# A change to a kernel

A Trainium2 kernel in Tile. Each change is traced through the code before it is run; then its result is given, and at the end why.

## The reference

~~~python
import numpy as np
def setup_inputs():
    batch, heads, seq, dim = (8, 12, 1024, 64)
    return {'Q': np.random.randn(batch, heads, seq, dim).astype(np.float32), 'K': np.random.randn(batch, heads, seq, dim).astype(np.float32), 'V': np.random.randn(batch, heads, seq, dim).astype(np.float32), 'stride': 64}
def reference(Q: np.ndarray, K: np.ndarray, V: np.ndarray, stride: int) -> np.ndarray:
    batch, heads, seq, dim = Q.shape
    scale = 1.0 / np.sqrt(dim)
    result = np.zeros_like(V)
    for i in range(seq):
        attend_positions = np.arange(0, seq, stride)
        q = Q[:, :, i:i + 1, :].copy()
        k = K[:, :, attend_positions, :].copy()
        v = V[:, :, attend_positions, :].copy()
        scores = np.einsum('bhqd,bhkd->bhqk', q, k) * scale
        weights = np.exp(scores - np.max(scores, axis=-1, keepdims=True))
        weights = weights / (np.sum(weights, axis=-1, keepdims=True) + 1e-10)
        result[:, :, i, :] = np.einsum('bhqk,bhkd->bhqd', weights, v)[:, :, 0, :]
    return result.astype(np.float32)
import numpy as _np_drawn
_drawn = setup_inputs
def setup_inputs():
    _np_drawn.random.seed(228257001)
    return _drawn()
~~~

## The kernel

This version passes the check below.

~~~python
import dataclasses
import math
from contextlib import ExitStack
import concourse.bass as bass
import concourse.tile as tile
from concourse import bass_utils, mybir
from concourse._compat import with_exitstack
FP32 = mybir.dt.float32
BF16 = mybir.dt.bfloat16
I16 = mybir.dt.int16
I32 = mybir.dt.int32
AF = mybir.ActivationFunctionType
ALU = mybir.AluOpType
def _ap_with(ap: bass.AP, new_ap, extra_offset: int = 0) -> bass.AP:
    return dataclasses.replace(
        ap, ap=[list(p) for p in new_ap], offset=ap.offset + extra_offset
    )
def _copy(nc, out: bass.AP, in_: bass.AP):
    sides = [
        mybir.BassSymbolicTensorAccessPattern(
            ap=side.ap, dtype=side.dtype, bass_ap=side,
            is_dma=True, for_custom_bir_dma=True,
        )
        for side in (in_, out)
    ]
    return nc.sync.add_instruction(
        mybir.InstDMACopy(
            name=nc.get_next_instruction_name(), engine=mybir.EngineType.SP,
            ins=sides[:1], outs=sides[1:], queue="qSPDynamicHW",
            mode="Copy",
        )
    )
class Program:
    ENGINES = ("PE", "DVE", "ACT", "POOL", "SP")
    def __init__(self, nc, tc):
        self.nc, self.tc, self.ops = nc, tc, []
        self.writer, self.readers = {}, {}
    def op(self, engine, fn, reads=(), writes=(), after=(), lane=None):
        i = len(self.ops)
        deps, own = set(after), set()
        for k in reads:
            deps.add(self.writer.get(k))
            own.add(self.writer.get(k))
        for k in writes:
            deps.update(self.readers.get(k, ()))
            deps.add(self.writer.get(k))
            own.add(self.writer.get(k))
        deps.discard(None)
        for k in reads:
            self.readers.setdefault(k, []).append(i)
        for k in writes:
            self.writer[k], self.readers[k] = i, []
        self.ops.append(dict(engine=engine, fn=fn, lane=lane or engine, deps=deps, own=own))
        return i
    def plan(self):
        known = {e: {} for e in self.ENGINES}
        before = {e: {} for e in self.ENGINES}
        signals = set()
        for i, o in enumerate(self.ops):
            e, waits = o["engine"], []
            for d in sorted(o["deps"], reverse=True):
                p = self.ops[d]
                if p["lane"] == e and (e == "PE" or d not in o["own"]):
                    continue
                if known[e].get(p["lane"], -1) >= d:
                    continue
                waits.append(d)
                for k, v in p["done"].items():
                    known[e][k] = max(known[e].get(k, -1), v)
            o["waits"] = waits
            signals.update(waits)
            done = dict(known[e])
            if o["lane"] == e:
                for k, v in before[e].items():
                    done[k] = max(done.get(k, -1), v)
                before[e] = done
            done[o["lane"]] = i
            o["done"] = done
        counts = {}
        for i, o in enumerate(self.ops):
            transfer = o["lane"] != o["engine"]
            o["step"] = 16 if transfer else int(i in signals)
            if o["step"]:
                counts[o["lane"]] = counts.get(o["lane"], 0) + o["step"]
            o["count"] = counts.get(o["lane"], 0)
        return counts
    def emit(self):
        nc = self.nc
        engines = {
            "PE": nc.tensor, "DVE": nc.vector, "ACT": nc.scalar,
            "POOL": nc.gpsimd, "SP": nc.sync,
        }
        counts = self.plan()
        sems = {lane: self.tc.alloc_semaphore(f"at_{lane}") for lane in counts}
        with self.tc.tile_critical(no_gpsimd_drain=True):
            for o in self.ops:
                for d in o["waits"]:
                    p = self.ops[d]
                    engines[o["engine"]].wait_ge(sems[p["lane"]], p["count"])
                r = o["fn"]()
                if o["step"]:
                    r.then_inc(sems[o["lane"]], o["step"])
            for lane, n in counts.items():
                if lane.startswith("out"):
                    nc.sync.wait_ge(sems[lane], n)
@with_exitstack
def kernel_body(
    ctx: ExitStack,
    tc: tile.TileContext,
    Q: bass.AP,
    K: bass.AP,
    V: bass.AP,
    stride: int,
    out: bass.AP,
):
    nc = tc.nc
    B, H, S, D = Q.shape
    NK = S // stride
    scale = 1.0 / math.sqrt(D)
    P = 128
    HG = 4
    NG = B * H // HG
    NC = NG // 2
    SD = S * D
    KW = P + NK
    assert B * H == NG * HG and S == 1024 and D == 64 and NK == 16
    QBUFS = 10
    OBUFS = 8
    sb = ctx.enter_context(tc.tile_pool(name="sb", bufs=1))
    ps = ctx.enter_context(tc.tile_pool(name="ps", bufs=1, space=bass.MemoryType.PSUM))
    k_raw = sb.tile([P, NC, D], FP32, name="k_raw")
    v_raw = sb.tile([P, NC, D], FP32, name="v_raw")
    qn = [sb.tile([P, 32 * D], FP32, name=f"qn{i}") for i in range(QBUFS)]
    out_sb = [sb.tile([P, 4, 8, D], FP32, name=f"out_sb{i}") for i in range(OBUFS)]
    qb = [sb.tile([P, 32 * D], BF16, name=f"qb{i}") for i in range(2)]
    qt = [sb.tile([P, 32 * D], BF16, name=f"qt{i}") for i in range(2)]
    rec = [sb.tile([P, 8, 4], FP32, name=f"rec{i}") for i in range(2)]
    w_all = sb.tile([P, 3, 8, P], BF16, name="w_all")
    v_all = sb.tile([P, 3, 4 * D + 4], BF16, name="v_all")
    w_bufs, v_bufs = [w_all[:, i] for i in range(3)], [v_all[:, i] for i in range(3)]
    k_t = sb.tile([P, NG, 2, KW], BF16, name="k_t")
    k_bf = sb.tile([P, NC, D], BF16, name="k_bf")
    k_r = sb.tile([P, NC, D], BF16, name="k_r")
    v_bf = sb.tile([P, NC, D], BF16, name="v_bf")
    v_rep = sb.tile([P, NC, 2, D], BF16, name="v_rep")
    identity = sb.tile([P, P], BF16, name="identity")
    perm_v = sb.tile([P, 2, 2, 2, 2, NK], BF16, name="perm_v")
    ahead4 = sb.tile([P, 4], I16, name="ahead4")
    slot4 = sb.tile([P, 4], I16, name="slot4")
    s_sel = sb.tile([P, 4], BF16, name="s_sel")
    mask = sb.tile([P, 4, D], BF16, name="mask")
    sc_ps = [ps.tile([P, 512], FP32, name=f"sc{i}") for i in range(2)]
    o_ps = [ps.tile([P, 3, 512], FP32, name=f"o{i}") for i in range(2)]
    prog = Program(nc, tc)
    op = prog.op
    sc_turn, o_turn, stored = [0], [0], {}
    def load(g):
        n = P if g < 2 else 32
        op("SP", lambda: _copy(
            nc, qn[g % QBUFS],
            _ap_with(Q, [[HG * SD // n, n], [1, HG * SD // n]], g * HG * SD),
        ), writes=[f"qn{g % QBUFS}"], lane=f"q{g % QBUFS}")
    kv_src = [[stride * D, P], [2 * HG * SD, NC], [1, D]]
    def load_rows(name, tile_, src):
        op("SP", lambda: nc.sync.dma_start(tile_, _ap_with(src, kv_src)),
           writes=[name], lane=name)
    load_rows("k_raw", k_raw, K)
    load(0)
    load_rows("v_raw", v_raw, V)
    for g in range(1, QBUFS):
        load(g)
    op("POOL", lambda: nc.gpsimd.iota(ahead4, pattern=[[-16, 4]], base=64, channel_multiplier=1),
       writes=["ahead4"])
    op("POOL", lambda: nc.gpsimd.memset(identity, 0.0), writes=["identity"])
    op("POOL", lambda: nc.gpsimd.affine_select(
        out=identity, in_=identity, compare_op=ALU.not_equal, fill=1.0, base=0,
        pattern=[[-1, P]], channel_multiplier=1,
    ), reads=["identity"], writes=["identity"])
    id_v = identity.rearrange("p (c b a k) -> p c b a k", c=2, b=2, a=2)
    for c in range(2):
        for a in range(2):
            op("POOL", lambda c=c, a=a: nc.gpsimd.tensor_copy(
                out=perm_v[:, c, a],
                in_=id_v[:, c, :, a].unsqueeze(2).to_broadcast([P, 2, 2, NK]),
            ), reads=["identity"], writes=[f"perm{c}{a}"])
    op("DVE", lambda: nc.vector.memset(k_t[:, 0:8], 0.0),
       writes=[f"k_t0{c}{s}" for c in range(2) for s in range(4)])
    op("DVE", lambda: nc.vector.memset(w_all, 0.0),
       writes=[f"w{i}{a}" for i in range(3) for a in range(2)])
    op("POOL", lambda: nc.gpsimd.memset(k_t[:, 8:NG], 0.0),
       writes=[f"k_t{m}{c}{s}" for m in (1, 2) for c in range(2) for s in range(4)])
    op("DVE", lambda: nc.vector.tensor_single_scalar(
        out=slot4, in_=ahead4, scalar=48, op=ALU.bitwise_and
    ), reads=["ahead4"], writes=["slot4"])
    op("DVE", lambda: nc.vector.tensor_single_scalar(
        out=s_sel, in_=slot4, scalar=0, op=ALU.is_equal
    ), reads=["slot4"], writes=["s_sel"])
    op("DVE", lambda: nc.vector.tensor_copy(
        out=v_all[:, :, 4 * D :], in_=s_sel.unsqueeze(1).to_broadcast([P, 3, 4])
    ), reads=["s_sel"], writes=["vs"])
    op("DVE", lambda: nc.vector.tensor_copy(
        out=mask, in_=s_sel.unsqueeze(2).to_broadcast([P, 4, D])
    ), reads=["s_sel"], writes=["mask"])
    def key_rows(m):
        part = slice(4 * m, 4 * m + 4)
        op("ACT", lambda: nc.scalar.copy(k_bf[:, part], k_raw[:, part]),
           reads=["k_raw"], writes=[f"k_bf{m}"])
        op("DVE", lambda: nc.vector.transpose(
            k_r[:, part].rearrange("p n d -> p (n d)").bitcast(I32),
            k_bf[:, part].rearrange("p n d -> p (n d)").bitcast(I32),
        ), reads=[f"k_bf{m}"], writes=[f"k_r{m}"])
    def keys(m, c):
        for s in range(4):
            src, dst, col = 32 * (2 * c + s % 2), 32 * (2 * (s % 2) + s // 2), NK + 32 * s
            e, fn = ("DVE", nc.vector.tensor_copy) if m == 0 and s >= 2 else ("ACT", nc.scalar.copy)
            op(e, lambda fn=fn, s=s, src=src, dst=dst, col=col: fn(
                k_t[dst : dst + 32, 8 * m + c : 8 * m + 8 : 2, :, col : col + NK],
                k_r[src : src + 32, 4 * m : 4 * m + 4].rearrange(
                    "p n (a k f) -> p a n f k", a=2, f=2
                )[:, s // 2],
            ), reads=[f"k_r{m}"], writes=[f"k_t{m}{c}{s}"])
    def sc_buf():
        sc_turn[0] += 1
        return sc_turn[0] % 2
    def value_rows(n):
        for c in range(2):
            b = sc_buf()
            vp = sc_ps[b][:, 0 : NC // 2 * D].rearrange("p (n d) -> p n d", d=D)
            op("PE", lambda vp=vp, c=c: nc.tensor.matmul(
                vp, lhsT=perm_v[:, c].rearrange("p a b e k -> p (a b e k)"),
                rhs=v_bf[:, 6 * n : 6 * n + 6], start=True, stop=True,
            ), reads=["v_bf"] + [f"perm{c}{a}" for a in range(2)],
               writes=[f"sc{b}0", f"sc{b}1"])
            op("DVE", lambda vp=vp, c=c: nc.vector.tensor_copy(
                out=v_rep[:, 6 * n : 6 * n + 6, c], in_=vp
            ), reads=[f"sc{b}0", f"sc{b}1"], writes=[f"v_rep{n}{c}"])
    def values(g):
        v = v_bufs[g % 3]
        op("POOL", lambda: nc.gpsimd.tensor_tensor(
            out=v[:, 0 : 4 * D].rearrange("p (s d) -> p s d", s=4), in0=mask,
            in1=v_rep[:, g // 2, g % 2].unsqueeze(1).to_broadcast([P, 4, D]),
            op=ALU.mult,
        ), reads=["mask", f"v_rep{g // 12}{g % 2}"], writes=[f"v{g % 3}"],
           after=[stored[g - OBUFS]] if g >= OBUFS else [])
    half = 16 * D
    def cast(g):
        q, b = qn[g % QBUFS], qb[g % 2]
        if g >= 4:
            e, fn = ("POOL", nc.gpsimd.tensor_copy) if g % 2 else ("ACT", nc.scalar.copy)
            op(e, lambda: fn(b, q), reads=[f"qn{g % QBUFS}"], writes=[f"qb{g % 2}0", f"qb{g % 2}1"])
            return
        op("POOL", lambda: nc.gpsimd.tensor_copy(out=b[:, 0:half], in_=q[:, 0:half]),
           reads=[f"qn{g % QBUFS}"], writes=[f"qb{g % 2}0"])
        op("ACT", lambda: nc.scalar.copy(b[:, half:], q[:, half:]),
           reads=[f"qn{g % QBUFS}"], writes=[f"qb{g % 2}1"])
    def transpose(g):
        op("DVE", lambda: nc.vector.transpose(qt[g % 2].bitcast(I32), qb[g % 2].bitcast(I32)),
           reads=[f"qb{g % 2}0", f"qb{g % 2}1"], writes=[f"qt{g % 2}"])
    def scores(g):
        s = sc_buf()
        sc, q, w = sc_ps[s], qt[g % 2], w_bufs[g % 3]
        for e in range(2):
            for f in range(2):
                op("PE", lambda e=e, f=f: nc.tensor.matmul(
                    sc, lhsT=k_t[:, g, f, NK * (1 - e) : NK * (1 - e) + P],
                    rhs=_ap_with(
                        q, [q.ap[0], [D, 8], [16 * D, 2], [2, 32]],
                        extra_offset=8 * D * e + f,
                    ),
                    start=e + f == 0, stop=e + f == 2,
                ), reads=[f"qt{g % 2}"] + [f"k_t{g // 8}{g % 2}{i}" for i in range(4)],
                   writes=[f"sc{s}0", f"sc{s}1"])
        for a in range(2):
            wa = w[64 * a : 64 * a + 64]
            op("ACT", lambda a=a, wa=wa: nc.scalar.activation(
                out=_ap_with(wa, [wa.ap[0], [P, 8], [1, 2], [2, 32]], extra_offset=64 * a),
                in_=sc[64 * a : 64 * a + 64].rearrange("p (t x q) -> p t x q", t=8, x=2),
                func=AF.Exp, bias=0.0, scale=scale,
            ), reads=[f"sc{s}{a}"], writes=[f"w{g % 3}{a}"])
    def outputs(g, c):
        i0, n = ((0, 3), (3, 2), (5, 3))[c]
        t = o_turn[0] % 2
        o_turn[0] += 1
        o_buf, o_key, to_key = o_ps[t], f"o{t}", f"out{g % OBUFS}{c}"
        w, v, slot = w_bufs[g % 3], v_bufs[g % 3], out_sb[g % OBUFS]
        for i in range(n):
            op("PE", lambda i=i: nc.tensor.matmul(
                o_buf[:, i, 0 : 4 * D + 4], lhsT=w[:, i0 + i], rhs=v, start=True, stop=True,
            ), reads=[f"w{g % 3}0", f"w{g % 3}1", f"v{g % 3}", "vs"], writes=[o_key])
        r = rec[g % 2][:, i0 : i0 + n]
        o = o_buf[:, 0:n, 0 : 4 * D].rearrange("p i (s d) -> p i s d", s=4)
        to = slot[:, :, i0 : i0 + n].rearrange("p s i d -> p i s d")
        by = r.unsqueeze(3).to_broadcast([P, n, 4, D])
        r_key = f"rec{g % 2}{c}"
        sums = op("DVE", lambda: nc.vector.reciprocal(r, o_buf[:, 0:n, 4 * D : 4 * D + 4]),
                  reads=[o_key], writes=[r_key])
        if c < 2:
            op("DVE", lambda: nc.vector.tensor_tensor(out=to, in0=o, in1=by, op=ALU.mult),
               reads=[o_key, r_key], writes=[to_key])
        else:
            op("ACT", lambda: nc.scalar.copy(to, o), reads=[o_key], writes=[to_key], after=[sums])
            op("POOL", lambda: nc.gpsimd.tensor_tensor(out=to, in0=to, in1=by, op=ALU.mult),
               reads=[to_key, r_key], writes=[to_key])
    def store(g):
        o = out_sb[g % OBUFS]
        stored[g] = op("SP", lambda: _copy(
            nc,
            _ap_with(out, [[16 * D, P], [2 * SD, 2], [1, 16 * D]], g * HG * SD),
            _ap_with(o, [o.ap[0], [1, 1], [1, 32 * D]]),
        ), reads=[f"out{g % OBUFS}{c}" for c in range(3)], lane=f"out{g % OBUFS}")
    key_rows(0)
    keys(0, 0)
    cast(0)
    transpose(0)
    keys(0, 1)
    scores(0)
    cast(1)
    op("DVE", lambda: nc.vector.tensor_copy(out=v_bf, in_=v_raw), reads=["v_raw"], writes=["v_bf"])
    value_rows(0)
    values(0)
    values(1)
    transpose(1)
    cast(2)
    def ahead(g):
        if g + 2 < NG:
            transpose(g + 2)
        if g + 1 < NG:
            scores(g + 1)
        if g + 2 < NG:
            values(g + 2)
        if g + 3 < NG:
            cast(g + 3)
    for g in range(NG):
        if g > 0:
            ahead(g)
        for c in range(3):
            outputs(g, c)
        if g == 0:
            ahead(g)
        if g in (1, 5):
            key_rows(g // 4 + 1)
        if g in (2, 3, 6, 7):
            keys(g // 4 + 1, g % 4 - 2)
        if g == 4:
            value_rows(1)
        store(g)
        if g + QBUFS < NG:
            load(g + QBUFS)
    prog.emit()
_INS = ['Q', 'K', 'V', 'stride']
_OUTS = [((8, 12, 1024, 64), 'float32')]
_NUMBERS = {'stride': 64}
def kernel(**inputs):
    import numpy as _np
    import concourse.bacc as _bacc
    import concourse.tile as _tile
    from concourse import mybir as _mybir
    from concourse.bass_utils import run_bass_kernel_spmd as _run
    nc = _bacc.Bacc("TRN2", target_bir_lowering=False, num_devices=1)
    arrays, args = {}, []
    for name in _INS:
        if name in _NUMBERS:
            args.append(_NUMBERS[name])
            continue
        a = _np.ascontiguousarray(inputs[name])
        if a.dtype.kind in "iu":
            a = a.astype(_np.int64)
        arrays[f"in_{name}_dram"] = a
        args.append(nc.dram_tensor(f"in_{name}_dram", a.shape, _mybir.dt.from_np(a.dtype), kind="ExternalInput").ap())
    for i, (shape, dtype) in enumerate(_OUTS):
        dt = _mybir.dt.from_np(_np.dtype(dtype))
        args.append(nc.dram_tensor(f"out_{i}_dram", shape, dt, kind="ExternalOutput").ap())
    with _tile.TileContext(nc) as tc:
        kernel_body(tc, *args)
    r = _run(nc, [arrays], core_ids=[0])
    got = tuple(r.results[0][f"out_{i}_dram"] for i in range(len(_OUTS)))
    return got[0]
~~~

## The check

Each version is built for the chip and then run in the instruction-level simulator with its race detector on. The run must end, and the outputs must be finite and agree with the reference within bounds. A version can fail by a data race, a semaphore race, a deadlock, NaN or inf, wrong values, a read of memory that it has not written, or a refusal by the build. The simulator fills memory that was never written with NaN and refuses most reads of bytes that still belong to an earlier tile. Tile gives a tile its slot at its first write; tiles of one tag take their slots in the order in which the code first writes them, while other ready work may be reordered; a deadlock over slots is found when the kernel is built.

## Change 1, to the kernel above

~~~diff
--- before.py
+++ after.py
@@ -35,7 +35,7 @@
     def __init__(self, nc, tc):
         self.nc, self.tc, self.ops = nc, tc, []
         self.writer, self.readers = {}, {}
-    def op(self, engine, fn, reads=(), writes=(), after=(), lane=None):
+    def op(self, engine, fn, reads=(), writes=(), after=(), lane=None, gate=None, gates=()):
         i = len(self.ops)
         deps, own = set(after), set()
         for k in reads:
@@ -50,23 +50,40 @@
             self.readers.setdefault(k, []).append(i)
         for k in writes:
             self.writer[k], self.readers[k] = i, []
-        self.ops.append(dict(engine=engine, fn=fn, lane=lane or engine, deps=deps, own=own))
+        self.ops.append(dict(
+            engine=engine, fn=fn, lane=lane or engine, deps=deps, own=own,
+            gate=gate, gates=gates,
+        ))
         return i
     def plan(self):
         known = {e: {} for e in self.ENGINES}
         before = {e: {} for e in self.ENGINES}
         signals = set()
+        carriers = {}
+        for i, o in enumerate(self.ops):
+            if o["gate"]:
+                carriers.setdefault(o["gate"], []).append(i)
+        def learn(e, d):
+            for k, v in self.ops[d]["done"].items():
+                known[e][k] = max(known[e].get(k, -1), v)
         for i, o in enumerate(self.ops):
             e, waits = o["engine"], []
+            if e == "PE":
+                for gate, n in o["gates"]:
+                    assert carriers[gate][n - 1] < i, (i, gate, n)
+                    learn(e, carriers[gate][n - 1])
             for d in sorted(o["deps"], reverse=True):
                 p = self.ops[d]
                 if p["lane"] == e and (e == "PE" or d not in o["own"]):
                     continue
                 if known[e].get(p["lane"], -1) >= d:
                     continue
+                assert e != "PE", ("PE needs more gates", i, d, p["lane"])
+                while self.ops[d]["gate"]:
+                    assert any(self.ops[j]["lane"] == p["lane"] for j in range(d + 1, i)), (i, o, d, p)
+                    d = next(j for j in range(d + 1, i) if self.ops[j]["lane"] == p["lane"])
                 waits.append(d)
-                for k, v in p["done"].items():
-                    known[e][k] = max(known[e].get(k, -1), v)
+                learn(e, d)
             o["waits"] = waits
             signals.update(waits)
             done = dict(known[e])
@@ -79,30 +96,39 @@
         counts = {}
         for i, o in enumerate(self.ops):
             transfer = o["lane"] != o["engine"]
-            o["step"] = 16 if transfer else int(i in signals)
+            o["step"] = 16 if transfer else int(i in signals or o["engine"] == "PE")
+            if o["gate"]:
+                assert not transfer and i not in signals
+                o["step"] = 0
             if o["step"]:
                 counts[o["lane"]] = counts.get(o["lane"], 0) + o["step"]
             o["count"] = counts.get(o["lane"], 0)
-        return counts
-    def emit(self):
+        return counts, list(carriers)
+    def emit(self, pe):
         nc = self.nc
         engines = {
             "PE": nc.tensor, "DVE": nc.vector, "ACT": nc.scalar,
             "POOL": nc.gpsimd, "SP": nc.sync,
         }
-        counts = self.plan()
+        counts, names = self.plan()
         sems = {lane: self.tc.alloc_semaphore(f"at_{lane}") for lane in counts}
+        gates = {name: self.tc.alloc_semaphore(f"gate_{name}") for name in names}
         with self.tc.tile_critical(no_gpsimd_drain=True):
             for o in self.ops:
+                if o["engine"] == "PE":
+                    continue
                 for d in o["waits"]:
                     p = self.ops[d]
                     engines[o["engine"]].wait_ge(sems[p["lane"]], p["count"])
                 r = o["fn"]()
-                if o["step"]:
+                if o["gate"]:
+                    r.then_inc(gates[o["gate"]], 1)
+                elif o["step"]:
                     r.then_inc(sems[o["lane"]], o["step"])
             for lane, n in counts.items():
                 if lane.startswith("out"):
                     nc.sync.wait_ge(sems[lane], n)
+            pe(sems["PE"], gates)
 @with_exitstack
 def kernel_body(
     ctx: ExitStack,
@@ -123,43 +149,44 @@
     NC = NG // 2
     SD = S * D
     KW = P + NK
-    assert B * H == NG * HG and S == 1024 and D == 64 and NK == 16
+    TURN = 4
+    assert B * H == NG * HG and S == 1024 and D == 64 and NK == 16 and NG % TURN == 0
     QBUFS = 10
     OBUFS = 8
     sb = ctx.enter_context(tc.tile_pool(name="sb", bufs=1))
     ps = ctx.enter_context(tc.tile_pool(name="ps", bufs=1, space=bass.MemoryType.PSUM))
+    edge = sb.tile([P, 32], FP32, name="edge")
     k_raw = sb.tile([P, NC, D], FP32, name="k_raw")
     v_raw = sb.tile([P, NC, D], FP32, name="v_raw")
+    k_bf = sb.tile([P, NC, D], BF16, name="k_bf")
+    identity = sb.tile([P, P], BF16, name="identity")
     qn = [sb.tile([P, 32 * D], FP32, name=f"qn{i}") for i in range(QBUFS)]
+    qb = [sb.tile([P, 32 * D], BF16, name=f"qb{i}") for i in range(2)]
     out_sb = [sb.tile([P, 4, 8, D], FP32, name=f"out_sb{i}") for i in range(OBUFS)]
-    qb = [sb.tile([P, 32 * D], BF16, name=f"qb{i}") for i in range(2)]
     qt = [sb.tile([P, 32 * D], BF16, name=f"qt{i}") for i in range(2)]
     rec = [sb.tile([P, 8, 4], FP32, name=f"rec{i}") for i in range(2)]
-    w_all = sb.tile([P, 3, 8, P], BF16, name="w_all")
-    v_all = sb.tile([P, 3, 4 * D + 4], BF16, name="v_all")
-    w_bufs, v_bufs = [w_all[:, i] for i in range(3)], [v_all[:, i] for i in range(3)]
-    k_t = sb.tile([P, NG, 2, KW], BF16, name="k_t")
-    k_bf = sb.tile([P, NC, D], BF16, name="k_bf")
+    w_all = sb.tile([P, 2, 8, P], BF16, name="w_all")
+    v_all = sb.tile([P, 4, 4 * D + 4], BF16, name="v_all")
+    w_bufs, v_bufs = [w_all[:, i] for i in range(2)], [v_all[:, i] for i in range(4)]
+    k_t = sb.tile([P, NG + 1, 2, KW], BF16, name="k_t")
     k_r = sb.tile([P, NC, D], BF16, name="k_r")
     v_bf = sb.tile([P, NC, D], BF16, name="v_bf")
     v_rep = sb.tile([P, NC, 2, D], BF16, name="v_rep")
-    identity = sb.tile([P, P], BF16, name="identity")
     perm_v = sb.tile([P, 2, 2, 2, 2, NK], BF16, name="perm_v")
-    ahead4 = sb.tile([P, 4], I16, name="ahead4")
-    slot4 = sb.tile([P, 4], I16, name="slot4")
     s_sel = sb.tile([P, 4], BF16, name="s_sel")
     mask = sb.tile([P, 4, D], BF16, name="mask")
     sc_ps = [ps.tile([P, 512], FP32, name=f"sc{i}") for i in range(2)]
     o_ps = [ps.tile([P, 3, 512], FP32, name=f"o{i}") for i in range(2)]
     prog = Program(nc, tc)
     op = prog.op
-    sc_turn, o_turn, stored = [0], [0], {}
+    stored = {}
+    blocks = ((0, 3), (3, 2), (5, 3))
     def load(g):
         n = P if g < 2 else 32
         op("SP", lambda: _copy(
             nc, qn[g % QBUFS],
             _ap_with(Q, [[HG * SD // n, n], [1, HG * SD // n]], g * HG * SD),
-        ), writes=[f"qn{g % QBUFS}"], lane=f"q{g % QBUFS}")
+        ), writes=[f"qn{g % QBUFS}{h}" for h in range(2)], lane=f"q{g % QBUFS}")
     kv_src = [[stride * D, P], [2 * HG * SD, NC], [1, D]]
     def load_rows(name, tile_, src):
         op("SP", lambda: nc.sync.dma_start(tile_, _ap_with(src, kv_src)),
@@ -169,8 +196,6 @@
     load_rows("v_raw", v_raw, V)
     for g in range(1, QBUFS):
         load(g)
-    op("POOL", lambda: nc.gpsimd.iota(ahead4, pattern=[[-16, 4]], base=64, channel_multiplier=1),
-       writes=["ahead4"])
     op("POOL", lambda: nc.gpsimd.memset(identity, 0.0), writes=["identity"])
     op("POOL", lambda: nc.gpsimd.affine_select(
         out=identity, in_=identity, compare_op=ALU.not_equal, fill=1.0, base=0,
@@ -183,110 +208,102 @@
                 out=perm_v[:, c, a],
                 in_=id_v[:, c, :, a].unsqueeze(2).to_broadcast([P, 2, 2, NK]),
             ), reads=["identity"], writes=[f"perm{c}{a}"])
-    op("DVE", lambda: nc.vector.memset(k_t[:, 0:8], 0.0),
-       writes=[f"k_t0{c}{s}" for c in range(2) for s in range(4)])
+    op("DVE", lambda: nc.vector.memset(k_t, 0.0),
+       writes=[f"k_t{m}{c}{s}" for m in range(2) for c in range(2) for s in range(4)],
+       gate="scaled")
     op("DVE", lambda: nc.vector.memset(w_all, 0.0),
-       writes=[f"w{i}{a}" for i in range(3) for a in range(2)])
-    op("POOL", lambda: nc.gpsimd.memset(k_t[:, 8:NG], 0.0),
-       writes=[f"k_t{m}{c}{s}" for m in (1, 2) for c in range(2) for s in range(4)])
-    op("DVE", lambda: nc.vector.tensor_single_scalar(
-        out=slot4, in_=ahead4, scalar=48, op=ALU.bitwise_and
-    ), reads=["ahead4"], writes=["slot4"])
-    op("DVE", lambda: nc.vector.tensor_single_scalar(
-        out=s_sel, in_=slot4, scalar=0, op=ALU.is_equal
-    ), reads=["slot4"], writes=["s_sel"])
-    op("DVE", lambda: nc.vector.tensor_copy(
-        out=v_all[:, :, 4 * D :], in_=s_sel.unsqueeze(1).to_broadcast([P, 3, 4])
-    ), reads=["s_sel"], writes=["vs"])
-    op("DVE", lambda: nc.vector.tensor_copy(
+       writes=[f"w{i}{a}" for i in range(2) for a in range(2)], gate="scaled")
+    op("DVE", lambda: nc.vector.tensor_reduce(
+        out=s_sel, in_=identity.rearrange("p (h s k) -> p s h k", h=2, s=4),
+        op=ALU.max, axis=mybir.AxisListType.XY,
+    ), reads=["identity"], writes=["s_sel"])
+    op("POOL", lambda: nc.gpsimd.tensor_copy(
+        out=v_all[:, :, 4 * D :], in_=s_sel.unsqueeze(1).to_broadcast([P, 4, 4])
+    ), reads=["s_sel"], writes=["ones"])
+    op("POOL", lambda: nc.gpsimd.tensor_copy(
         out=mask, in_=s_sel.unsqueeze(2).to_broadcast([P, 4, D])
     ), reads=["s_sel"], writes=["mask"])
+    halves = (slice(0, 4), slice(4, NC))
     def key_rows(m):
-        part = slice(4 * m, 4 * m + 4)
+        part = halves[m]
         op("ACT", lambda: nc.scalar.copy(k_bf[:, part], k_raw[:, part]),
            reads=["k_raw"], writes=[f"k_bf{m}"])
         op("DVE", lambda: nc.vector.transpose(
             k_r[:, part].rearrange("p n d -> p (n d)").bitcast(I32),
             k_bf[:, part].rearrange("p n d -> p (n d)").bitcast(I32),
         ), reads=[f"k_bf{m}"], writes=[f"k_r{m}"])
-    def keys(m, c):
-        for s in range(4):
-            src, dst, col = 32 * (2 * c + s % 2), 32 * (2 * (s % 2) + s // 2), NK + 32 * s
-            e, fn = ("DVE", nc.vector.tensor_copy) if m == 0 and s >= 2 else ("ACT", nc.scalar.copy)
-            op(e, lambda fn=fn, s=s, src=src, dst=dst, col=col: fn(
-                k_t[dst : dst + 32, 8 * m + c : 8 * m + 8 : 2, :, col : col + NK],
-                k_r[src : src + 32, 4 * m : 4 * m + 4].rearrange(
-                    "p n (a k f) -> p a n f k", a=2, f=2
-                )[:, s // 2],
-            ), reads=[f"k_r{m}"], writes=[f"k_t{m}{c}{s}"])
-    def sc_buf():
-        sc_turn[0] += 1
-        return sc_turn[0] % 2
+    def keys(m, c, s):
+        part = halves[m]
+        src, dst, col = 32 * (2 * c + s % 2), 32 * (2 * (s % 2) + s // 2), NK + 32 * s
+        e, fn = ("POOL", nc.gpsimd.tensor_copy) if m == 0 and s >= 2 else ("ACT", nc.scalar.copy)
+        op(e, lambda: fn(
+            k_t[dst : dst + 32, 2 * part.start + c : 2 * part.stop : 2, :, col : col + NK],
+            k_r[src : src + 32, part].rearrange(
+                "p n (a k f) -> p a n f k", a=2, f=2
+            )[:, s // 2],
+        ), reads=[f"k_r{m}"] + ["mask", "turn"] * (e == "POOL"),
+           writes=[f"k_t{m}{c}{s}"] + ["turn"] * (e == "POOL"), gate="copied" if (m, c, s) == (0, 1, 1) else None)
+    def value_sums(n):
+        rows = o_ps[n][:, 0:2, 0 : NC // 2 * D].rearrange("p c (n d) -> p c n d", d=D)
+        for c in range(2):
+            r = nc.tensor.matmul(
+                rows[:, c], lhsT=perm_v[:, c].rearrange("p a b e k -> p (a b e k)"),
+                rhs=v_bf[:, 6 * n : 6 * n + 6], start=True, stop=True,
+            )
+        return r
     def value_rows(n):
-        for c in range(2):
-            b = sc_buf()
-            vp = sc_ps[b][:, 0 : NC // 2 * D].rearrange("p (n d) -> p n d", d=D)
-            op("PE", lambda vp=vp, c=c: nc.tensor.matmul(
-                vp, lhsT=perm_v[:, c].rearrange("p a b e k -> p (a b e k)"),
-                rhs=v_bf[:, 6 * n : 6 * n + 6], start=True, stop=True,
-            ), reads=["v_bf"] + [f"perm{c}{a}" for a in range(2)],
-               writes=[f"sc{b}0", f"sc{b}1"])
-            op("DVE", lambda vp=vp, c=c: nc.vector.tensor_copy(
-                out=v_rep[:, 6 * n : 6 * n + 6, c], in_=vp
-            ), reads=[f"sc{b}0", f"sc{b}1"], writes=[f"v_rep{n}{c}"])
+        op("PE", None, reads=["v_bf"] + [f"perm{c}{a}" for c in range(2) for a in range(2)],
+           writes=[f"o{n}"], gates=[("value", 1)])
+        rows = o_ps[n][:, 0:2, 0 : NC // 2 * D].rearrange("p c (n d) -> p c n d", d=D)
+        op("DVE", lambda: nc.vector.tensor_copy(
+            out=v_rep[:, 6 * n : 6 * n + 6].rearrange("p n c d -> p c n d"), in_=rows
+        ), reads=[f"o{n}"], writes=[f"v_rep{n}"])
     def values(g):
-        v = v_bufs[g % 3]
+        v = v_bufs[g % 4]
         op("POOL", lambda: nc.gpsimd.tensor_tensor(
             out=v[:, 0 : 4 * D].rearrange("p (s d) -> p s d", s=4), in0=mask,
             in1=v_rep[:, g // 2, g % 2].unsqueeze(1).to_broadcast([P, 4, D]),
             op=ALU.mult,
-        ), reads=["mask", f"v_rep{g // 12}{g % 2}"], writes=[f"v{g % 3}"],
-           after=[stored[g - OBUFS]] if g >= OBUFS else [])
+        ), reads=["mask", "v_rep0", "v_rep1"], writes=[f"v{g % 4}"], gate="masked")
     half = 16 * D
     def cast(g):
         q, b = qn[g % QBUFS], qb[g % 2]
-        if g >= 4:
-            e, fn = ("POOL", nc.gpsimd.tensor_copy) if g % 2 else ("ACT", nc.scalar.copy)
-            op(e, lambda: fn(b, q), reads=[f"qn{g % QBUFS}"], writes=[f"qb{g % 2}0", f"qb{g % 2}1"])
+        op("ACT", lambda: nc.scalar.copy(b[:, half:], q[:, half:]),
+           reads=[f"qn{g % QBUFS}1"], writes=[f"qb{g % 2}1"])
+        op("POOL", lambda: nc.gpsimd.tensor_copy(out=b[:, 0:half], in_=q[:, 0:half]),
+           reads=[f"qn{g % QBUFS}0"] + [f"qb{g % 2}1"] * (g >= 3) + ["turn"] * (g < 2),
+           writes=[f"qb{g % 2}0"] + ["turn"] * (g < 2))
+    def transpose(g):
+        k_in = {0: "00", 1: "01", 8: "10", 9: "11"}.get(g)
+        op("DVE", lambda: nc.vector.transpose(qt[g % 2].bitcast(I32), qb[g % 2].bitcast(I32)),
+           reads=[f"qb{g % 2}0", f"qb{g % 2}1"] + [f"k_t{k_in}{s}" for s in range(4) if k_in],
+           writes=[f"qt{g % 2}"], gate="turned")
+    def scores(g):
+        s = g % 2
+        op("PE", None,
+           reads=[f"qt{g % 2}"] + [f"k_t{int(min(g, NG - 1) >= 8)}{g % 2}{i}" for i in range(4)],
+           writes=[f"sc{s}0", f"sc{s}1"], gates=[("turned", g + 1)])
+        if g == NG:
             return
-        op("POOL", lambda: nc.gpsimd.tensor_copy(out=b[:, 0:half], in_=q[:, 0:half]),
-           reads=[f"qn{g % QBUFS}"], writes=[f"qb{g % 2}0"])
-        op("ACT", lambda: nc.scalar.copy(b[:, half:], q[:, half:]),
-           reads=[f"qn{g % QBUFS}"], writes=[f"qb{g % 2}1"])
-    def transpose(g):
-        op("DVE", lambda: nc.vector.transpose(qt[g % 2].bitcast(I32), qb[g % 2].bitcast(I32)),
-           reads=[f"qb{g % 2}0", f"qb{g % 2}1"], writes=[f"qt{g % 2}"])
-    def scores(g):
-        s = sc_buf()
-        sc, q, w = sc_ps[s], qt[g % 2], w_bufs[g % 3]
-        for e in range(2):
-            for f in range(2):
-                op("PE", lambda e=e, f=f: nc.tensor.matmul(
-                    sc, lhsT=k_t[:, g, f, NK * (1 - e) : NK * (1 - e) + P],
-                    rhs=_ap_with(
-                        q, [q.ap[0], [D, 8], [16 * D, 2], [2, 32]],
-                        extra_offset=8 * D * e + f,
-                    ),
-                    start=e + f == 0, stop=e + f == 2,
-                ), reads=[f"qt{g % 2}"] + [f"k_t{g // 8}{g % 2}{i}" for i in range(4)],
-                   writes=[f"sc{s}0", f"sc{s}1"])
+        sc, w = sc_ps[s], w_bufs[g % 2]
         for a in range(2):
             wa = w[64 * a : 64 * a + 64]
             op("ACT", lambda a=a, wa=wa: nc.scalar.activation(
                 out=_ap_with(wa, [wa.ap[0], [P, 8], [1, 2], [2, 32]], extra_offset=64 * a),
                 in_=sc[64 * a : 64 * a + 64].rearrange("p (t x q) -> p t x q", t=8, x=2),
                 func=AF.Exp, bias=0.0, scale=scale,
-            ), reads=[f"sc{s}{a}"], writes=[f"w{g % 3}{a}"])
+            ), reads=[f"sc{s}{a}"], writes=[f"w{g % 2}{a}"], gate="raised" if a else None,
+               after=[stored[g - OBUFS]] if a and g >= OBUFS else [])
     def outputs(g, c):
-        i0, n = ((0, 3), (3, 2), (5, 3))[c]
-        t = o_turn[0] % 2
-        o_turn[0] += 1
+        t = (3 * g + c) % 2
         o_buf, o_key, to_key = o_ps[t], f"o{t}", f"out{g % OBUFS}{c}"
-        w, v, slot = w_bufs[g % 3], v_bufs[g % 3], out_sb[g % OBUFS]
-        for i in range(n):
-            op("PE", lambda i=i: nc.tensor.matmul(
-                o_buf[:, i, 0 : 4 * D + 4], lhsT=w[:, i0 + i], rhs=v, start=True, stop=True,
-            ), reads=[f"w{g % 3}0", f"w{g % 3}1", f"v{g % 3}", "vs"], writes=[o_key])
+        i0, n = blocks[c]
+        op("PE", None, reads=[f"w{g % 2}0", f"w{g % 2}1", f"v{g % 4}", "ones"], writes=[o_key],
+           gates=[
+               [("raised", g + 1), ("masked", g + 1), ("scaled", 2 * g + 2)],
+               [("copied", g + 1)], [("scaled", 2 * g + 3)],
+           ][c])
+        slot = out_sb[g % OBUFS]
         r = rec[g % 2][:, i0 : i0 + n]
         o = o_buf[:, 0:n, 0 : 4 * D].rearrange("p i (s d) -> p i s d", s=4)
         to = slot[:, :, i0 : i0 + n].rearrange("p s i d -> p i s d")
@@ -296,9 +313,10 @@
                   reads=[o_key], writes=[r_key])
         if c < 2:
             op("DVE", lambda: nc.vector.tensor_tensor(out=to, in0=o, in1=by, op=ALU.mult),
-               reads=[o_key, r_key], writes=[to_key])
+               reads=[o_key, r_key], writes=[to_key], gate="scaled")
         else:
-            op("ACT", lambda: nc.scalar.copy(to, o), reads=[o_key], writes=[to_key], after=[sums])
+            op("ACT", lambda: nc.scalar.copy(to, o), reads=[o_key], writes=[to_key, f"copy{g}"],
+               after=[sums])
             op("POOL", lambda: nc.gpsimd.tensor_tensor(out=to, in0=to, in1=by, op=ALU.mult),
                reads=[to_key, r_key], writes=[to_key])
     def store(g):
@@ -309,44 +327,84 @@
             _ap_with(o, [o.ap[0], [1, 1], [1, 32 * D]]),
         ), reads=[f"out{g % OBUFS}{c}" for c in range(3)], lane=f"out{g % OBUFS}")
     key_rows(0)
-    keys(0, 0)
+    for s in range(4):
+        keys(0, 0, s)
     cast(0)
     transpose(0)
-    keys(0, 1)
+    for s in range(4):
+        keys(0, 1, s)
     scores(0)
     cast(1)
-    op("DVE", lambda: nc.vector.tensor_copy(out=v_bf, in_=v_raw), reads=["v_raw"], writes=["v_bf"])
+    op("POOL", lambda: nc.gpsimd.tensor_copy(out=v_bf, in_=v_raw), reads=["v_raw"],
+       writes=["v_bf"], gate="value")
     value_rows(0)
+    transpose(1)
+    value_rows(1)
     values(0)
     values(1)
-    transpose(1)
     cast(2)
-    def ahead(g):
+    for g in range(NG):
         if g + 2 < NG:
             transpose(g + 2)
-        if g + 1 < NG:
-            scores(g + 1)
+        if g + 3 < NG:
+            cast(g + 3)
         if g + 2 < NG:
             values(g + 2)
-        if g + 3 < NG:
-            cast(g + 3)
-    for g in range(NG):
-        if g > 0:
-            ahead(g)
+        scores(g + 1)
         for c in range(3):
             outputs(g, c)
-        if g == 0:
-            ahead(g)
-        if g in (1, 5):
-            key_rows(g // 4 + 1)
-        if g in (2, 3, 6, 7):
-            keys(g // 4 + 1, g % 4 - 2)
-        if g == 4:
-            value_rows(1)
+        if g == 1:
+            key_rows(1)
+        if 2 <= g < 6:
+            for i in range(2 * g - 4, 2 * g - 2):
+                keys(1, i // 4, i % 4)
+        op("ACT", lambda: nc.scalar.nop(), reads=[f"copy{g}"], gate="copied")
+        if g == NG - 2:
+            op("DVE", lambda: nc.vector.nop(), gate="turned")
         store(g)
         if g + QBUFS < NG:
             load(g + QBUFS)
-    prog.emit()
+    def pe_stream(done, gates):
+        pe = nc.tensor
+        def score_products(g, k):
+            for e in range(2):
+                for f in range(2):
+                    r = pe.matmul(
+                        sc_ps[g % 2], lhsT=k_t[:, k, f, NK * (1 - e) : NK * (1 - e) + P],
+                        rhs=_ap_with(
+                            qt[g % 2], [qt[g % 2].ap[0], [D, 8], [16 * D, 2], [2, 32]],
+                            extra_offset=8 * D * e + f,
+                        ),
+                        start=e + f == 0, stop=e + f == 2,
+                    )
+            r.then_inc(done, 1)
+        pe.wait_ge(gates["turned"], 1)
+        score_products(0, 0)
+        pe.wait_ge(gates["value"], 1)
+        for n in range(2):
+            value_sums(n).then_inc(done, 1)
+        with pe.Fori(0, NG // TURN) as turn:
+            for j in range(TURN):
+                pe.wait_ge(gates["turned"], j + 2)
+                score_products(j + 1, turn * TURN + (j + 1))
+                for c, (i0, n) in enumerate(blocks):
+                    if c == 0:
+                        pe.wait_ge(gates["raised"], j + 1)
+                        pe.wait_ge(gates["masked"], j + 1)
+                    if c == 1:
+                        pe.wait_ge(gates["copied"], j + 1)
+                    else:
+                        pe.wait_ge(gates["scaled"], 2 * j + 2 + c // 2)
+                    for i in range(n):
+                        r = pe.matmul(
+                            o_ps[(3 * j + c) % 2][:, i, 0 : 4 * D + 4],
+                            lhsT=w_bufs[j % 2][:, i0 + i], rhs=v_bufs[j % 4],
+                            start=True, stop=True,
+                        )
+                    r.then_inc(done, 1)
+            for name, n in (("turned", 1), ("raised", 1), ("masked", 1), ("scaled", 2), ("copied", 1)):
+                pe.sem_inc(gates[name], -n * TURN)
+    prog.emit(pe_stream)
 _INS = ['Q', 'K', 'V', 'stride']
 _OUTS = [((8, 12, 1024, 64), 'float32')]
 _NUMBERS = {'stride': 64}
~~~

### Trace

**1. The hunks.**
- `op` gains `gate`/`gates`. `plan` lets PE learn only through gates and moves a wait on a gated op to the next ungated op of that lane. Every PE op steps `at_PE` by 1.
- `emit` skips PE ops, increments `gate_*`, then calls `pe`.
- Tiles: `edge` is added, `w_all` has 2 slots, `v_all` 4, `k_t` NG+1; `ahead4` and `slot4` go.
- `load` uses keys `qn{i}0/1`. One DVE memset covers `k_t`; both memsets carry `scaled`. `s_sel` comes from `tensor_reduce`; `ones` and `mask` move to POOL.
- `keys` runs in two halves, partly on POOL; (0,1,1) carries `copied`.
- `value_rows` uses `o_ps[n]`; `values` carries `masked` and loses its `stored` wait.
- `transpose` carries `turned`; the second Exp carries `raised` and the `stored` wait.
- The main loop adds an ACT nop (`copied`) and a DVE nop (`turned`). PE runs a `Fori` of 6 turns × 4 groups, with `sem_inc(-n*TURN)` after each turn.

**2. Values.** Old `s_sel`: (64+p−16s)&48 == 0, so (p/16 mod 4) == s. New: column = 64h+16s+k, max over h,k of identity, which is the same set. `keys` with m=0 writes groups c:8:2 (4 entries, n 0..3); m=1 writes 8+c:24:2 (8 entries, n 4..11). `rows` takes 384 columns in each of banks 0 and 1 of `o_ps[n]`, within 512. `scores(24)` reads `k_t[:,24]`, zeroed by the memset, and `qt0`; nobody reads its `sc0`. POOL `keys` s=2 copies partitions 0..31 to 32..63; the Trainium skill does not say whether a GpSimd copy may shift partitions, so this stays open. `edge` is never touched, and no printed line shows its fate.

**3. Loop against plan.** With g=4·turn+j: `o_ps[(3j+c)%2]` equals (3g+c)%2, and `w` j%2, `v` j%4, `sc`/`qt` (j+1)%2 agree. The PE op order is scores(0), values 0 and 1, then scores(g+1), c0, c1, c2, one `done` each, as in `pe_stream`. Absolute thresholds are turned g+2, raised g+1, masked g+1, scaled 2g+2 and 2g+3, copied g+1. After subtracting 4·turn (8·turn for scaled) they match the loop's constants.

**4. Do totals suffice?** turned has 24 transposes + 1 nop = 25, and g=23 needs 25. scaled has 2+48 and needs 49. copied has 1+24 and needs 24. raised has 24, masked 24. No count falls short.

**5. Do the plan asserts hold for PE?**
- scores(0): carrier transpose(0) reads `k_t00*`, so the keys are known.
- value_rows(0): `v_bf` is a POOL op whose `done` includes the earlier `perm` copies.
- outputs(g,0): `o_buf` was last read by DVE in outputs(g−1,1), scaled carrier 2g+2. For g=0, `o0` is read by the `v_rep0` copy; values(0) reads `v_rep0` and `v_rep1`, so `masked` 1 covers both banks.
- outputs(g,1): the previous readers are the reciprocal and ACT copy of (g−1,2). Carrier g+1 is the nop of iteration g−1, which reads `copy{g-1}`, an own dependency, so it waits for the copy; the copy waited on `sums`.
- outputs(g,2): carrier 2g+3 is the scaling of (g,0).
- scores(g+1) overwrites `sc[(g+1)%2]`, read by the Exps of g−1. outputs(g−1,0) learned raised g, which covers them.
- scores(8) onwards read `k_t10*` or `k_t11*`, learned at transpose(8) and transpose(9).

These asserts hold.

**6. Moved waits on gated ops.** values(0) reads `mask`, already known through the POOL `keys`. cast(g+3) waits on transpose(g+1); the next ungated DVE op is the reciprocal of the previous iteration, which precedes it in the list. For g=0, transpose(1) is followed by the `v_rep1` copy. cast(2) needs transpose(0), followed by the `v_rep0` copy. cast(0) writes fresh buffers. The ACT key (0,0,0) waits on the gated memsets, which resolve to `tensor_reduce` or are already known from `k_r0`. The Exp a=1 of g writes `w{..}1`, last written by a gated ACT op and an own dependency. ACT waited on PE scores(g), whose `done` includes ACT through raised, so it is skipped. values(g+2) likewise waits first on PE outputs(g−2,2), which knows values(g−2). store(g) reads `out{}0` and `out{}1`, written by gated DVE ops. It first waits on the POOL scaling of c=2, which knows the reciprocal of (g,2), later on DVE than both. No assert fires.

**7. The removed `stored` wait.** Writers of `out_sb[g%8]` depend on store(g−8) as reader. The Exp a=1 of g, itself on ACT, waits on `stored[g-8]`, PE learns it by raised g+1, and DVE learns it from PE. At g=8, scores(8) is listed in iteration 7, after store(0). That reuse is ordered.

**8. Nops as carriers.** The Trainium skill, page "PSUM — Partial Sum Buffer", warns that an increment on a nop is no completion signal. The ACT nop follows an explicit wait on the copy's own semaphore, so the signal is sound. The DVE nop at g=22 opens turned 25 for scores(24), which reads `qt0`, written by transpose(22) and covered by turned 23. But `done` of the nop claims all earlier DVE work, including the scaling of outputs(22,0) and (22,1). PE still waits at run time on scaled 48 for outputs(23,0) and copied 24 for (23,1). outputs(23,0) writes `o1`, and scaled 48 covers its reader (22,1). The false claim harms nothing at the PE.

**9. Is the decrement ordered with waits and increments?** `pe.sem_inc(gates[name], -n * TURN)` runs on the PE sequencer after the last waits of the turn. End of turn 0:
- turned: PE last waited for ≥5 (transpose(4)). transpose(6), in iteration 4, follows `done` of (3,2) through the reciprocal before it, so its +1 may land before or after the −4.
- masked: waited ≥4. values(4) and values(5) wait on outputs(0,2) and (1,2), so their increments are unordered with the −4.
- scaled: waited ≥9. The scaling of (3,1) fires after PE's c=1 and can straddle the −8.
- raised: Exp(4) follows scores(4) and races the −4; copied 5 follows `done` of (3,2) and races it too.

Nothing orders these increments, transpose(6)'s included, with the decrement. The sums commute, however: PE is the only waiter, its sequencer performs the decrement before the next turn's waits, and each gate after its initial carriers has one in-order producer. So value + 4·turn (8·turn for scaled) is the absolute count, and each wait is met by one particular increment. No value goes negative: the lowest are raised 4−4, masked 4−4 and copied 4−4 = 0. On the chip this is sound if the adds are atomic; the Trainium skill does not say how a relative decrement is treated by the detector.

**10. Deadlock?** DVE transpose(g+2) needs scores(g), issued earlier. ACT cast(g+3) needs a reciprocal of g−1. Every wait points earlier in list order, and PE's order matches the list, so no cycle forms.

**11. Weighing.** No data fault is certain. The riskiest new construct is the per-turn decrement of five gates amid unordered increments; it is closed arithmetically by the single waiter and `pe.wait_ge(gates["turned"], j + 2)` preceding `sem_inc` in one stream. Next are the nop carriers, closed by `reads=[f"copy{g}"]`, then the POOL partition shift, the dynamic `lhsT` index and the unused `edge`, which the printed lines leave open. The forecast is a pass, with a semaphore race or a build refusal as the main alternatives.

Verdict before the run: it passes the check (chance of passing: 57 in 100).

### Result

The version passed the check. It also gave the right result on a Trainium2 chip.

## Why change 1 passed

A near version failed with a data race:

~~~text
RaceCondition: Serialization hazard (Pool instruction with Q7 core 2 writing SBUF partitions 32-47 then Pool instruction with Q7 core 0 writing SBUF partitions 32-47): the earlier instruction is Pool instruction #13 and engine Pool is only synchronized with Pool instructions through #7 when the current instruction issues; two Q7 cores both reading, or both writing, the same 16 SBUF partitions at the same time can corrupt data and hang the Pool engine (seen on trn2 hardware). Make the Pool engine wait for the earlier instruction's completion before it issues the current one.
Earlier instruction:
[cut]
~~~

From that version to this one:

~~~diff
--- before.py
+++ after.py
@@ -242,5 +242,6 @@
                 "p n (a k f) -> p a n f k", a=2, f=2
             )[:, s // 2],
-        ), reads=[f"k_r{m}"], writes=[f"k_t{m}{c}{s}"], gate="copied" if (m, c, s) == (0, 1, 1) else None)
+        ), reads=[f"k_r{m}"] + ["mask", "turn"] * (e == "POOL"),
+           writes=[f"k_t{m}{c}{s}"] + ["turn"] * (e == "POOL"), gate="copied" if (m, c, s) == (0, 1, 1) else None)
     def value_sums(n):
         rows = o_ps[n][:, 0:2, 0 : NC // 2 * D].rearrange("p c (n d) -> p c n d", d=D)
@@ -271,5 +272,6 @@
            reads=[f"qn{g % QBUFS}1"], writes=[f"qb{g % 2}1"])
         op("POOL", lambda: nc.gpsimd.tensor_copy(out=b[:, 0:half], in_=q[:, 0:half]),
-           reads=[f"qn{g % QBUFS}0"] + [f"qb{g % 2}1"] * (g >= 3), writes=[f"qb{g % 2}0"])
+           reads=[f"qn{g % QBUFS}0"] + [f"qb{g % 2}1"] * (g >= 3) + ["turn"] * (g < 2),
+           writes=[f"qb{g % 2}0"] + ["turn"] * (g < 2))
     def transpose(g):
         k_in = {0: "00", 1: "01", 8: "10", 9: "11"}.get(g)
~~~

The weak place was the move of the m=0, s≥2 `keys` copies from DVE to POOL. All four write from a partition other than 0, and three shift partitions: s=2 reads 0..31 (c=0) or 64..95 (c=1) and writes `k_t[32:64]`. In a Pool compute instruction, Q7 cores count from the operand's start partition, so core 0 writes partitions 32-47. A full 128-partition Pool write, such as `mask` or the cast into `b[:, 0:half]`, writes them from core 2.

The deciding rule is the message's: two cores reading, or writing, the same 16 partitions at once can corrupt data and hang the engine, so Pool must wait for the earlier instruction. The Trainium skill, page "GPSIMD Engine Reference", agrees that consecutive Pool instructions are no barrier between cores.

Except on PE, where it skips them all, `plan` skips a same-lane dependency unless it is in `own`. The near version shared no key between these ops, so no wait was emitted. Counting Pool ops from the identity memset, the s=2 copy is ninth, with `mask` eighth and cast(1) fourteenth; the printed part of the message names neither instruction, but its cores fix their kinds: only the s=2 copies write on Pool from partition 32, so the later instruction is an s=2 copy and the earlier, from core 2, is a full-width write.

Here `["mask", "turn"] * (e == "POOL")` makes the first copy wait for `mask`. The `turn` key, read and written, then chains the four copies with cast(0) and cast(1). In the original kernel these copies ran on DVE.

The trace in hindsight. The pass was reached without the deciding cause: no step traces the `"turn"` key. Step 2 left the POOL partition shift open as a legality doubt, and step 11 ranked the gate decrement first.

Step 6 is right in "values(0) reads `mask`, already known through the POOL `keys`", but it did not remark that the read of `mask` in `keys` is what orders the Q7 cores.

Step 8's "claims all earlier DVE work" is right; its nop argument held. Step 9's closing rested on arithmetic and on atomic adds, and left the detector's treatment of the decrement open.

The result settles the decrement, the dynamic `lhsT` index, the unused `edge` and the shifted copy: all built, passed the check, and gave right values on the chip.

To carry over. When a copy whose operands start at a partition other than 0 moves to GpSimd, check that an explicit wait separates it from each neighbouring Pool instruction that reads, or writes, the same partitions from another Q7 core, even in a different tile.
